# A change to a kernel

A Trainium2 kernel in raw Bass for eight cores. Each change is traced through the code before it is run; then its result is given, and at the end why.

## The inputs

From the reference program:

~~~python
D_MODEL = 1024
BATCH = 8
SEQ = 4096
DEPTH = 2
DEC_BATCH = 8
DEC_SEQ = 32
PAST_LEN = 4096
CHUNK = 64
N_EVEN = (DEPTH + 1) // 2
N_ODD = DEPTH // 2
POOL_GROUPS = 4
POOL_WINDOWS = (2, 4, 8, 16)
POOL_WIDTH = D_MODEL // 2
POOL_GROUP_DIM = POOL_WIDTH // POOL_GROUPS
POOL_HIST = max(POOL_WINDOWS) - 1
ATT_WIDTH = D_MODEL // 2
ATT_HEADS = 8
ATT_HEAD_DIM = ATT_WIDTH // ATT_HEADS
LEFT_CHUNKS = 8
BAND = LEFT_CHUNKS * CHUNK
REL_CLIP = 128
ML_WIDTH = D_MODEL
ML_HEADS = 4
ML_HEAD_DIM = ML_WIDTH // ML_HEADS
EVEN_IN = 2 * POOL_WIDTH + 4 * ATT_WIDTH
ODD_IN = 5 * ML_WIDTH + 2 * ML_HEADS
RMS_EPS = 1e-6
LN_EPS = 1e-6
def setup_inputs(seed: int = 0) -> dict:
    key = jax.random.key(seed)
    ks = jax.random.split(key, 20)
    nrm = jax.random.normal
    f32 = jnp.float32
    cache_rows = min(BAND, PAST_LEN)
    b_i = 0.1 * nrm(ks[16], (N_ODD, ML_HEADS), f32)
    b_f = jnp.linspace(3.0, 6.0, ML_HEADS, dtype=f32)[None, :] + 0.1 * nrm(ks[17], (N_ODD, ML_HEADS), f32)
    return {
        "x_prompt": nrm(ks[0], (BATCH, SEQ, D_MODEL), f32),
        "x_sample": nrm(ks[1], (DEC_BATCH, DEC_SEQ, D_MODEL), f32),
        "cache_pool": nrm(ks[2], (N_EVEN, DEC_BATCH, POOL_HIST, POOL_WIDTH), f32),
        "cache_k": nrm(ks[3], (N_EVEN, DEC_BATCH, cache_rows, ATT_HEADS, ATT_HEAD_DIM), f32),
        "cache_v": nrm(ks[4], (N_EVEN, DEC_BATCH, cache_rows, ATT_HEADS, ATT_HEAD_DIM), f32),
        "state_C": 0.05 * nrm(ks[5], (N_ODD, DEC_BATCH, ML_HEADS, ML_HEAD_DIM, ML_HEAD_DIM), f32),
        "state_n": 0.5 * jnp.abs(nrm(ks[6], (N_ODD, DEC_BATCH, ML_HEADS, ML_HEAD_DIM), f32)),
        "state_m": nrm(ks[7], (N_ODD, DEC_BATCH, ML_HEADS), f32),
        "norm_pre": 1.0 + 0.05 * nrm(ks[8], (DEPTH, D_MODEL), f32),
        "norm_post": 1.0 + 0.05 * nrm(ks[9], (DEPTH, D_MODEL), f32),
        "w_in_even": nrm(ks[10], (N_EVEN, D_MODEL, EVEN_IN), f32) * D_MODEL ** -0.5,
        "w_pool_mix": nrm(ks[11], (N_EVEN, POOL_GROUPS, POOL_GROUP_DIM, POOL_GROUP_DIM), f32) * POOL_GROUP_DIM ** -0.5,
        "pool_scale": 1.0 + 0.1 * nrm(ks[12], (N_EVEN, POOL_WIDTH), f32),
        "rel_bias": 0.5 * nrm(ks[13], (N_EVEN, ATT_HEADS, 2 * REL_CLIP + 1), f32),
        "w_out_even": nrm(ks[14], (N_EVEN, POOL_WIDTH + ATT_WIDTH, D_MODEL), f32) * (POOL_WIDTH + ATT_WIDTH) ** -0.5,
        "w_in_odd": nrm(ks[15], (N_ODD, D_MODEL, ODD_IN), f32) * D_MODEL ** -0.5,
        "b_gate_odd": jnp.concatenate([b_i, b_f], axis=-1),
        "mlstm_norm": 1.0 + 0.05 * nrm(ks[18], (N_ODD, ML_WIDTH), f32),
        "w_out_odd": nrm(ks[19], (N_ODD, ML_WIDTH, D_MODEL), f32) * ML_WIDTH ** -0.5,
    }
~~~

## The kernel

This version passes the check below. Parts that the changes do not touch are left out, as marked.

~~~python
import numpy as np
from contextlib import ExitStack
import concourse.bass as bass
import concourse.mybir as mybir
from concourse.bass_utils import run_bass_kernel_spmd
F32 = mybir.dt.float32
BF16 = mybir.dt.bfloat16
ALU = mybir.AluOpType
AF = mybir.ActivationFunctionType
AX = mybir.AxisListType
D = 1024
T = 4096
NS = 32
NMT = 8
# ... lines 15 to 17 left out
class Sig:
# ... lines 19 to 24 left out
        self.layer = 0
# ... lines 26 to 30 left out
    def tick(self, *key):
        self.n += self.by
        self.marks[self.flat(key)] = self.n
        return self.sem, self.by
    def at(self, *key):
        if "second" not in self.marks:
            return self.sem, 1
        return self.sem, self.marks[self.flat(key)]
    def in_layer(self, layer, *key):
        if "second" not in self.marks:
            return self.sem, 1
        return self.sem, self.marks[(layer,) + self.flat(key)[1:]]
    def now(self):
        return self.sem, self.n
# ... lines 45 to 48 left out
    def wait_ge(self, sem, value):
        if self.met.get(sem.name, 0) < value:
            self.met[sem.name] = value
            self.e.wait_ge(sem, value)
class Banks:
    def __init__(self, marks, ring, layer=0):
        self.marks = marks
        self.layer = layer
        self.size = ring
        self.area = {}
        self.before = {}
# ... lines 60 to 62 left out
        self.before[key] = [self.held[a] for a in areas if a in self.held]
# ... lines 64 to 77 left out
SIGNALS = (
    "pe_hT", "pe_bank", "pe_S", "pe_pv", "pe_attT", "pe_out", "pe_kT", "pe_ro", "pe_upd", "pe_outT",
    "a_sq", "a_h", "a_bank", "a_tanh", "a_exp", "a_e4", "a_post", "a_kT", "a_m", "a_C", "a_hc", "a_ctr",
    "v_const", "v_e4", "v_hT", "v_V", "v_gate", "v_pool", "v_mix", "v_PT", "v_nrm", "v_atk", "v_att", "v_y", "v_res",
    "v_m", "v_wv", "v_S", "v_st", "v_C", "v_out", "v_oT", "v_sg",
# ... lines 83 to 94 stand in the diff
def parts(m, j):
    return [p for p in GROUPS[j] if m or p[0] >= 0]
def groups_of(m):
    return [(hp, j) for hp in range(4) for j in range(5) if parts(m, j)]
def l0_order(banks):
    order = []
    later = []
    def step(*s):
        order.append(s)
# ... lines 104 to 114 left out
        kind = item[0]
# ... lines 116 to 121 left out
        if kind in ("gp", "ga"):
# ... lines 123 to 133 left out
        items = []
# ... lines 135 to 138 left out
        for kind in ("k", "q", "u", "ga", "gp"):
# ... lines 140 to 147 left out
    def spread_pool(m, items):
        at = min(2, len(items))
        items.insert(at, ("call", ("pool", m)))
        for g in range(4):
            at = min(at + (2 if g < 3 else 5), len(items))
            items.insert(at, ("call", ("pooled", m, g)) + ((("hist", m),) if g == 3 and m < NMT - 1 else ()))
    def sample_items():
        items = [("pool_p", NMT - 1, 0), ("s_hT",)] + [("s_feat", kind) for kind in ("q", "k", "u", "ga", "gp")]
        items.append(("call", ("s_cv",)))
# ... lines 157 to 162 stand in the diff
    def round_items(r):
        items = []
        new = in_proj(r + 1) if r + 1 < NMT else []
# ... lines 166 to 183 left out
        if r >= 1:
            first = items.index(("hT", g0 + 3)) + 1 if r + 1 < NMT else 6 if r < NMT else 0
# ... lines 186 to 192 stand in the diff
    for g in (0, 1):
        step("sq", g)
        step("h", g)
# ... lines 196 to 198 left out
    for r in range(-1, NMT):
        items = round_items(r)
# ... lines 201 to 225 left out
            pending.append((r, hp, j))
        while items:
# ... lines 228 to 233 stand in the diff
    step("s_pool")
    for g in range(4):
        step("s_pooled", g)
# ... lines 237 to 240 left out
    items = round_items(NMT)
    for hp in range(4):
# ... lines 243 to 246 left out
        if hp < 3:
            banks.fill(("S", "s", hp + 1, 0), "S")
            step("s_qk", hp + 1)
# ... lines 250 to 255 stand in the diff
    while later:
        passed()
# ... lines 258 to 279 left out
def l1_order(banks):
    order = []
# ... lines 282 to 290 left out
    def put(s):
        kind = s[0]
        if kind in ("hT", "kT", "outT", "ctr", "cin"):
            banks.ring(s)
        elif kind in DENSE and s not in banks.area:
            lead(s)
        elif kind in ("S", "gT"):
            banks.fill(s, "S")
        elif kind == "ro":
            banks.fill(s, "ro")
        elif kind == "upd":
            banks.fill(s, "S" if s[2] % 2 else "upd")
        order.append(s)
        if kind in DENSE:
            passed()
        if kind == "gate":
            for n, name in ((1, "g1"), (2, "g2"), (9, "gT"), (10, "g4")):
                after(n, (name, s[1]))
        elif kind == "k" and s[2] == 1:
            after(1, ("kT", s[1]))
        elif kind == "z":
            after(1, ("zg", s[1], s[2]))
        elif kind == "upd" and s[2] % 2 == 1:
            nxt = pos(s[1]) + 1
            if s[1] != "s" and nxt < len(CHUNKS) and tile_of(CHUNKS[nxt]) == tile_of(s[1]):
                after(1, ("cb", CHUNKS[nxt], s[2] // 2))
        elif kind == "g4" and s[1] != "s" and s[1]:
            for hh in range(4):
                after(1 + hh // 2, ("cb", 4 * s[1], hh))
        elif kind == "out":
            after(1, ("y",) + s[1:])
            if s[2] == 1:
                after(1, ("rms", s[1]))
                after(3, ("res", s[1]))
# ... lines 325 to 327 left out
    def load(n):
        return [("ld", CHUNKS[n])] if n < len(CHUNKS) else []
    def prep(n, what):
        return [(what, CHUNKS[n])] if n < len(CHUNKS) else []
# ... lines 332 to 334 left out
        items = [("k", c, 0), ("k", c, 1), ("o", c, 0)]
# ... lines 336 to 342 left out
    def steps(c, p, pp, items):
# ... lines 344 to 356 left out
        if p is not None:
# ... lines 358 to 371 left out
            out[rest[1]][0].append(("hc", p, 1))
            for k in range(4):
# ... lines 374 to 388 stand in the diff
        items = dense(c, pp)
        at = steps(c, p, pp, items)
        for s in items:
            lead(s)
            for x in at[s][0]:
                put(x)
            put(s)
            for x in at[s][1]:
# ... lines 397 to 404 stand in the diff
            put(("hT", 0))
            order.extend(prep(3, "h") + load(5) + prep(4, "sq"))
            put(("hT", 1))
# ... lines 408 to 446 left out
def build_nc(marks):
    nc = bass.Bass("TRN2", target_bir_lowering=False)
    def din(name, shape):
        return nc.dram_tensor(name, shape, F32, kind="ExternalInput").ap()
    def dout(name, shape):
        return nc.dram_tensor(name, shape, F32, kind="ExternalOutput").ap()
    xp = din("xp", [T, D])
# ... lines 454 to 460 left out
    gpre = din("gpre", [128, 2, 8])
    gpost = din("gpost", [128, 2, D])
# ... lines 463 to 470 left out
    ident = din("ident", [128, 128])
    w1in = din("w1in", [128, 8, 5128])
    w1out = din("w1out", [128, 8, D])
    bgate = din("bgate", [128, 8])
    gmlT = din("gmlT", [128, 8])
    tri = din("tri", [128, 128])
# ... lines 477 to 490 left out
    x1d = nc.dram_tensor("x1d", [T, D], F32, kind="Internal").ap()
    x1sd = nc.dram_tensor("x1sd", [NS, D], F32, kind="Internal").ap()
    with ExitStack() as st:
# ... lines 494 to 502 stand in the diff
            for s in S.values():
                marks[("fence", layer, s.name)] = s.n
                s.layer = layer + 1
        with ExitStack() as st0:
            def sb0(name, shape, dt=F32):
                return st0.enter_context(nc.sbuf_tensor(name, shape, dt))
            def ps0(name, shape, dt=F32):
# ... lines 510 to 525 stand in the diff
            mixedT = sb0("mixedT", [128, 12, 512], BF16)
            ex = sb0("ex", [128, 3, 2, 512], BF16)
            tg = sb0("tg", [128, 2, 512])
            rr = sb0("rr", [128, 512])
            rcp = sb0("rcp", [128, 4, 2])
            atk = sb0("atk", [128, 2, 512], BF16)
# ... lines 532 to 540 stand in the diff
            corr_t = sb0("corr_t", [128, 4, 16])
            twos = sb0("twos", [128, 64], BF16)
            nhalf = sb0("nhalf", [128, 1])
            nb = sb0("nb", [128, 8, 2])
            ms = sb0("ms", [128, 40])
            rs = sb0("rs", [128, 40])
# ... lines 547 to 552 stand in the diff
            uTs = tg[:, 0, 128:320].rearrange("p (g t) -> p g t", g=4)
            qTs = tg[:, 0, 320:384].bitcast(BF16).rearrange("p (g t) -> p g t", g=4)
# ... lines 555 to 573 left out
            gs_all = [(m, hp, j) for m in range(NMT) for hp, j in groups_of(m)]
            ex_slot = {k: n % 3 for n, k in enumerate(gs_all)}
            ex_prev = {k: gs_all[n - 3] if n >= 3 else None for n, k in enumerate(gs_all)}
            def bank(key):
# ... lines 578 to 583 stand in the diff
                if g == 3:
                    return tA[:].rearrange("p a f -> p (a f)")[:, 0:D]
                return xr[:, g % 2, :]
# ... lines 587 to 590 left out
            def pe0(e):
# ... lines 592 to 601 left out
                def feat(key, out, kind, c, rhs):
                    co = W0_COL[kind] + c * 128
# ... lines 604 to 606 left out
                def tok(key, kind, lhs, nt):
                    co = W0_COL[{"kt": "k", "ut": "u"}.get(kind, kind)]
# ... lines 609 to 750 left out
            def act0(e):
# ... lines 752 to 766 left out
                for s in order:
# ... lines 768 to 840 left out
                    elif kind == "kTc":
                        q.wait_ge(*S["pe_hT"].at(s))
                        src = bank(s).bitcast(BF16).rearrange("p (k t) -> p k t", k=8)[:, 0:4, :]
# ... lines 844 to 847 left out
                    elif kind == "s_feat":
                        src = bank(s)[:, 0:4 * NS].rearrange("p (c t) -> p c t", c=4)
# ... lines 850 to 880 left out
            def dve0(e):
# ... lines 882 to 889 left out
                def pooled(m, g, ut, n, first):
                    w = POOLW[g]
                    last = ut[:, g, :]
                    if g < 2:
                        base, lo, k, i = 16 - (w - 1), -(w - 1), 1, 0
                        while k < w:
# ... lines 896 to 901 left out
                            last, base, k, i = tA[:, i % 2, :], 0, 2 * k, i + 1
                        q.wait_ge(*S["v_pool"].now())
                    else:
                        q.wait_ge(*S["g_sum"].at(m, g))
                        last = tB[:, 0 if g == 2 else 1, :]
# ... lines 907 to 935 left out
                    e.tensor_tensor(out=mixedT[:, 4 + hp, 0:NS], in0=pN[:, 0:NS], in1=rrs, op=ALU.mult).then_inc(*S["v_att"].tick("s", hp))
# ... lines 937 to 945 left out
                e.tensor_copy(out=identb[:], in_=identf[:]).then_inc(*S["v_const"].tick("identb"))
# ... lines 947 to 949 left out
                    e.tensor_scalar(out=pscale_t[:], in0=pscale_t[:], scalar1=0.5, scalar2=None, op0=ALU.mult).then_inc(*S["v_const"].tick("pscale"))
# ... lines 951 to 955 left out
                def gate(s):
# ... lines 957 to 969 left out
                def hT_out(key, out, nt, *ev):
                    q.wait_ge(*S["pe_hT"].at(key))
                    src = bank(key).bitcast(BF16).rearrange("p (k t) -> p k t", k=8)[:, :, 0:nt]
# ... lines 973 to 975 left out
                for s in order:
# ... lines 977 to 1013 left out
                    elif kind == "qk":
# ... lines 1015 to 1026 left out
                        e.tensor_tensor(out=x, in0=x, in1=t, op=ALU.mult).then_inc(*S["v_PT"].tick(s[1:]))
                    elif kind == "norm":
                        norm(*s[1:])
                    elif kind == "attT":
# ... lines 1031 to 1033 left out
                            q.wait_ge(*S["pe_out"].at("out", 4 * m - 5, 1))
                        e.tensor_copy(out=mixedT[:, att_chunk(m, hp), :], in_=bank(s).bitcast(BF16)[:, 0:512]).then_inc(*S["v_att"].tick(m, hp))
                        B.emptied(s, S["v_att"], m, hp)
# ... lines 1037 to 1047 stand in the diff
                        y(s[1], s[2], 128 if s[1] != "s" else NS)
                    elif kind == "s_hT":
                        q.wait_ge(*S["v_gate"].now())
                        hT_out(s, hTs[:, :, :], NS, "s")
                    elif kind == "s_feat" and s[1] in ("gp", "ga"):
                        q.wait_ge(*S["a_tanh"].at(s))
                        q.wait_ge(*S["v_nrm"].at("rg", NMT - 2, 3))
                        src = bank(s)[:, 0:4 * NS].rearrange("p (c t) -> p c t", c=4)
                        e.scalar_tensor_tensor(out=gpTs if s[1] == "gp" else gaTs, in0=tgs[:, 0 if s[1] == "gp" else 1, :, :], scalar=1.0, in1=src,
                                               op0=ALU.add, op1=ALU.mult).then_inc(*S["v_gate"].tick(s))
                        B.emptied(s, S["v_gate"], *s)
                    elif kind == "s_tok" and s[1] == "V":
                        q.wait_ge(*S["pe_bank"].at(s))
# ... lines 1061 to 1065 left out
                    elif kind == "s_mix":
                        q.wait_ge(*S["pe_bank"].at(s))
                        q.wait_ge(*S["v_gate"].at("s_feat", "gp"))
                        q.wait_ge(*S["pe_out"].at("out", 4 * NMT - 5, 1))
# ... lines 1070 to 1082 left out
                        e.tensor_tensor(out=x, in0=x, in1=ES[0:NS, h0:h0 + 2, 4, :], op=ALU.mult).then_inc(*S["v_PT"].tick("s", hp))
# ... lines 1084 to 1087 left out
            def pool0(e):
                q = Seq(e)
                def sums(m, g, ut, n):
# ... lines 1091 to 1094 left out
                    last = ut[:, g, :]
# ... lines 1096 to 1100 left out
                    while k < w:
# ... lines 1102 to 1107 left out
                        last, base, k, i = tB[:, i % 2, :], 0, 2 * k, i + 1
# ... lines 1109 to 1127 left out
                for kind in ("V", "k", "q", "u", "ga", "gp"):
                    co = W0_COL[kind]
# ... lines 1130 to 1135 left out
                e.dma_start(out=wmixb[:], in_=wmix).then_inc(*S["d_wmix"].tick(0))
                for s in order:
# ... lines 1138 to 1151 left out
                    elif s[0] == "s_x":
                        q.wait_ge(*S["a_h"].at(4 * NMT - 1))
                        e.dma_start(out=ckb, in_=ck.rearrange("(b p) f -> p b f", p=128)).then_inc(*S["d_ck"].tick(0))
                        rstd("s", NS, 32)
                    elif s[0] == "s_cv":
                        q.wait_ge(*S["pe_pv"].at(NMT - 2, 3, 4))
                        for blk in range(4):
# ... lines 1159 to 1168 stand in the diff
                        sums("s", 3, uTs, NS)
                    elif s[0] == "rms":
                        post("s", NS, 0)
                fence(q, 0)
            def sp0(e):
                q = Seq(e)
                for s in order:
                    kind = s[0]
                    if kind == "ld":
# ... lines 1178 to 1180 left out
                        e.dma_start(out=rows(g), in_=xp[g * 128:(g + 1) * 128, :]).then_inc(*rows_sig(g).tick(g))
                        if g == 0:
                            e.dma_start(out=identf[:], in_=ident).then_inc(*S["d_ident"].tick(0))
                            e.dma_start(out=gpre_t[:], in_=gpre).then_inc(*S["d_gpre"].tick(0))
                    if kind == "V" and s[1] == 0 and s[2] == 0:
                        for dst, src in ((pscale_t[:], pscale), (corr_t[:], corr), (gpost_t[:], gpost[:, 0, :])):
                            e.dma_start(out=dst, in_=src).then_inc(*S["d_const"].tick("all"))
                        e.dma_start(out=nb[:], in_=biasT[:, :, 2, 0:2]).then_inc(*S["d_small"].tick(0))
                        e.dma_start(out=maskf, in_=mask5[:, 0:5:4, :]).then_inc(*S["d_mask"].tick(0))
                        q.wait_ge(*S["d_wV"].at(0))
                        for p in range(2):
                            e.dma_start(out=biasf[:, 4 * p:4 * p + 4, :, :], in_=biasT[:, 4 * p:4 * p + 4, 0:2, :]).then_inc(*S["d_bias"].tick(p))
                    elif kind == "V" and s[1] == NMT - 1:
                        j = s[2]
                        q.wait_ge(*S["a_bank"].at(s))
                        e.dma_start(out=o_v_p[j * 128:(j + 1) * 128, :], in_=ostg[:, 0, :]).then_inc(*S["d_o0"].tick("v", j))
                    elif kind == "kt":
                        j = s[2]
                        q.wait_ge(*S["a_bank"].at(s))
                        e.dma_start(out=o_k_p[j * 128:(j + 1) * 128, :], in_=ostg[:, 1, :]).then_inc(*S["d_o1"].tick("k", j))
                    elif kind == "pool_p":
                        q.wait_ge(*S["a_bank"].at(s))
# ... lines 1203 to 1220 stand in the diff
                        q.wait_ge(*S["pe_bank"].at("pool_p", NMT - 1, 0))
                        e.dma_start(out=tA[0:15, 0, 0:512], in_=cpool).then_inc(*S["d_bias"].tick("cpool"))
                        e.dma_start(out=biasS_sb, in_=biasS.rearrange("p h d q -> p (h d q)")).then_inc(*S["d_bias"].tick("s"))
                    elif kind == "s_tok":
                        which = s[1]
                        q.wait_ge(*S["a_bank"].at(s))
                        if which == "ut":
                            e.dma_start(out=o_pool_s, in_=ostg[17:32, 0, :]).then_inc(*S["d_o0"].tick("pool_s"))
                        elif which == "kt":
                            e.dma_start(out=o_k_s, in_=ostg[0:NS, 1, :]).then_inc(*S["d_o1"].tick("k_s"))
                        else:
                            e.dma_start(out=o_v_s, in_=ostg[0:NS, 0, :]).then_inc(*S["d_o0"].tick("v_s"))
                    elif kind == "res":
                        q.wait_ge(*S["v_res"].at("s"))
                        e.dma_start(out=x1sd, in_=xr[0:NS, 0, :]).then_inc(*S["d_x1s"].tick("out"))
# ... lines 1236 to 1243 left out
        with ExitStack() as st1:
            def sb1(name, shape, dt=F32):
# ... lines 1246 to 1256 stand in the diff
            ktok = sb1("ktok", [128, 3, D], BF16)
            kT = sb1("kT1", [128, 2, 8, 128], BF16)
# ... lines 1259 to 1266 left out
            outm = sb1("outm", [128, D], BF16)
            outT = sb1("outT", [128, 8, 128], BF16)
            xq = sb1("xq1", [128, 2, D])
# ... lines 1270 to 1279 stand in the diff
            mall = sb1("mall", [4, 2, 5])
            Mt = sb1("Mt", [4, 4])
# ... lines 1282 to 1285 left out
            bgc = sb1("bgc", [36, 1])
# ... lines 1287 to 1308 left out
            def sl2(c):
                return pos(c) % 2
# ... lines 1311 to 1318 left out
            def par(r):
                return 1 if r == "s" else r % 2
            def pe1(e):
# ... lines 1322 to 1331 left out
                def project(s, half):
                    kind = s[0]
                    if half == 0:
# ... lines 1335 to 1344 stand in the diff
                            out, lhs, rhs = ring(s)[:, 0:n], W1["q"][:, kc, s[2] * 128:(s[2] + 1) * 128], hT[:, kc, 0:n]
                        elif kind == "gate":
                            n = 4 * 128 if s[1] != "s" else NS
                            out, lhs, rhs = ring(s)[0:36, 0:n], Wg[:, kc, :], hT[:, kc, 0:n]
                        else:
                            nt = rows_of(s[1])
                            t0 = in_tile(s[1]) * 128
                            lhs = outT[:, kc, 0:nt] if kind == "out" else hT[:, kc, t0:t0 + nt]
                            out, rhs = ring(s)[0:nt, :], W1[kind][:, kc, s[2] * 512:(s[2] + 1) * 512]
# ... lines 1354 to 1360 stand in the diff
                        project(s[1], 0)
                    elif kind in ("q", "gate", "k", "v", "o", "z", "out"):
# ... lines 1363 to 1371 left out
                    elif kind == "gT":
# ... lines 1373 to 1382 left out
                        e.matmul(out=pS[:, 32:32 + nj], lhsT=ones4[:, :], rhs=ddg[:].rearrange("p j h -> p (j h)")[:, 0:nj], start=True,
                                 stop=True).then_inc(*S["pe_S"].tick(s))
# ... lines 1385 to 1423 left out
                    elif kind == "cin":
# ... lines 1425 to 1434 left out
                        i.then_inc(*S["pe_bank"].tick(s))
                    elif kind == "ctr":
# ... lines 1437 to 1446 left out
                        i.then_inc(*S["pe_bank"].tick(s))
                fence(q, 1)
            def act1(e):
                q = Seq(e)
                def from_bank(key, out, src, scale=1.0):
                    q.wait_ge(*S["pe_bank"].at(key))
                    e.activation(out=out, in_=src, func=AF.Copy, scale=scale).then_inc(*S["a_bank"].tick(key))
                    B1.emptied(key, S["a_bank"], *key)
                for s in order1:
                    kind = s[0]
# ... lines 1457 to 1463 stand in the diff
                                     accum_out=ms[0:nt, pos(c):pos(c) + 1]).then_inc(*S["a_sq"].tick("l1", c))
                    elif kind == "h":
# ... lines 1466 to 1468 left out
                        if back(c, 2) is not None:
                            q.wait_ge(*S["pe_hT"].at("hT", back(c, 2)))
                        e.activation(out=h[0:nt, sl2(c), :], in_=xr[0:nt, sl2(c), :], func=AF.Copy, scale=rs[0:nt, pos(c):pos(c) + 1]).then_inc(*S["a_h"].tick("l1", c))
# ... lines 1472 to 1543 left out
                    elif kind == "out":
                        c, hf = s[1:]
                        nt = rows_of(c)
                        q.wait_ge(*S["pe_bank"].at(s))
                        q.wait_ge(*S["a_sq"].now())
                        q.wait_ge(*S["a_post"].now())
                        e.activation(out=junk[0:nt, 0:512], in_=ring(s)[0:nt, :], func=AF.Square, scale=1.0 / 32.0,
                                     accum_out=pms[0:nt, sl2(c), hf:hf + 1]).then_inc(*S["a_post"].tick("l1", c, hf))
                    elif kind == "ctr":
                        which, n = s[1:]
                        q.wait_ge(*S["pe_bank"].at(s))
# ... lines 1555 to 1563 left out
            def dve1(e):
                q = Seq(e)
# ... lines 1566 to 1578 stand in the diff
                        t0 = in_tile(c) * 128
                        q.wait_ge(*S["pe_hT"].at(s))
                        scaled_T(s, S["v_hT"], hT[:, :, t0:t0 + nt], nt, gpre_t[:, 1, :], "l1", c)
                    elif kind == "g1":
                        r = s[1]
                        n = 512 if r != "s" else NS
                        q.wait_ge(*S["pe_bank"].at("gate", r))
                        if tile_before(r) is not None:
                            q.wait_ge(*S["pe_S"].at("gT", tile_before(r)))
                        e.tensor_scalar(out=AC[:, 0, 0:n], in0=ring(("gate", r))[32:36, 0:n], scalar1=bgc[32:36, :], scalar2=None,
                                        op0=ALU.add).then_inc(*S["v_m"].tick("ig", r))
# ... lines 1590 to 1717 left out
                    elif kind == "outT":
# ... lines 1719 to 1722 left out
                        if back(c, 1) is not None:
                            q.wait_ge(*S["pe_bank"].at("out", back(c, 1), 1))
# ... lines 1725 to 1734 left out
                    elif kind == "res":
# ... lines 1736 to 1740 left out
                        q.wait_ge(*S["d_xq%d" % sl2(c)].at("l1", c))
                        e.scalar_tensor_tensor(out=x, in0=ysb[0:nt, :], scalar=prs[0:nt, sl2(c), 1:2], in1=x, op0=ALU.mult,
                                               op1=ALU.add).then_inc(*S["v_res"].tick("l1", c))
                    elif kind == "y":
                        c, hf = s[1:]
# ... lines 1746 to 1751 stand in the diff
                                        op=ALU.mult).then_inc(*S["v_y"].tick("l1", c, hf))
                        B1.emptied(key, S["v_y"], "l1", c, hf)
                    elif kind == "cin":
                        n = s[1]
                        q.wait_ge(*S["pe_bank"].at(s))
# ... lines 1757 to 1762 left out
            def pool1(e):
# ... lines 1764 to 1768 left out
                e.dma_start(out=Wg[:, :, 0:4], in_=w1in[:, :, 5124:5128]).then_inc(*S["d_w1g"].tick(0))
                e.dma_start(out=Wg[:, :, 32:36], in_=w1in[:, :, 5120:5124]).then_inc(*S["d_w1g"].tick(1))
                e.memset(mall[:, 0, 0:1], 0.0).then_inc(*S["g_set"].tick("m"))
                for s in order1:
# ... lines 1773 to 1788 left out
                    elif kind == "rms":
# ... lines 1790 to 1794 left out
                        e.tensor_tensor(out=a, in0=pms[0:nt, sl2(c), 0:1], in1=pms[0:nt, sl2(c), 1:2], op=ALU.add).then_inc(*S["g_prs"].tick("sum1", c))
                        q.wait_ge(*S["g_prs"].now())
                        e.tensor_scalar(out=a, in0=a, scalar1=EPS, scalar2=None, op0=ALU.add).then_inc(*S["g_prs"].tick("eps1", c))
                        q.wait_ge(*S["g_prs"].now())
# ... lines 1799 to 1811 stand in the diff
                fence(q, 1)
            def sp1(e):
                q = Seq(e)
                for s in order1:
                    kind = s[0]
                    if kind == "ld":
# ... lines 1818 to 1837 stand in the diff
                        if back(c, 2) is not None:
# ... lines 1839 to 1844 stand in the diff
                        c = s[1]
                        nt = rows_of(c)
                        q.wait_ge(*S["v_res"].at("l1", c))
                        dst = ys if c == "s" else yp[c * 128:(c + 1) * 128, :]
                        e.dma_start(out=dst, in_=xq[0:nt, sl2(c), :]).then_inc(*S["d_y%d" % sl2(c)].tick("l1", c))
                    elif kind == "ctr":
# ... lines 1851 to 1856 left out
                        else:
                            e.dma_start(out=on.rearrange("h (c k) -> (h c) k", c=2), in_=ctr[0:8, 0, 0:128]).then_inc(*S["d_ctr0"].tick(which, n))
                            m_at = mall[:, 1, 1:2] if which == "s" else mall[:, (NMT - 1) % 2, 4:5]
                            q.wait_ge(*S["v_m"].at("m", "s" if which == "s" else NMT - 1))
# ... lines 1861 to 1895 left out
def kernel(x_prompt, x_sample, cache_pool, cache_k, cache_v, state_C, state_n, state_m,
# ... lines 1897 to 1906 left out
    tri = np.triu(np.ones((128, 128), np.float32))
# ... lines 1908 to 1941 left out
~~~

## The check

Each version is built for the chip and then run in the instruction-level simulator with its race detector on. The run must end, and the outputs must be finite and agree with the reference within bounds. A version can fail by a data race, a semaphore race, a deadlock, NaN or inf, wrong values, a read of memory that it has not written, or a refusal by the build. The simulator fills memory that was never written with NaN and refuses most reads of bytes that still belong to an earlier tile.

## Change 1, to the kernel above

~~~diff
--- before.py
+++ after.py
@@ -83,12 +83,13 @@
     "g_set", "g_rs", "g_sum", "g_u", "g_res", "g_prs", "g_ln", "g_zero",
 )
 LOADS = (
-    "d_ident", "d_gpre", "d_const", "d_x0", "d_x1", "d_xq0", "d_xq1", "d_y0", "d_y1", "d_o0", "d_o1", "d_bias", "d_mask", "d_small", "d_wmix",
+    "d_ident", "d_gpre", "d_const", "d_x0", "d_x1", "d_xq0", "d_xq1", "d_xq2", "d_xq3", "d_y0", "d_y1", "d_y2", "d_y3", "d_o0", "d_o1", "d_bias", "d_mask", "d_small", "d_wmix",
     "d_wV", "d_wk", "d_wu", "d_wq", "d_wgp", "d_wga", "d_wout", "d_ck", "d_cv", "d_x1s",
     "d_c1", "d_x10", "d_x11", "d_ctr0", "d_ctr1", "d_n", "d_w1g", "d_w1k", "d_w1o", "d_w1z", "d_w1v", "d_w1q", "d_w1out",
 )
 W0_COL = {"u": 0, "q": 512, "k": 1024, "V": 1536, "gp": 2048, "ga": 2560}
 EARLY_W1 = ("k", "o", "z")
+LATE_W1 = ("q", "v", "out")
 W1_COL = {"q": 0, "k": 1024, "v": 2048, "o": 3072, "z": 4096}
 GROUPS = (((0, 0, 4),), ((-1, 0, 4),), ((-2, 0, 3), (3, 3, 4)), ((-3, 0, 2), (2, 2, 4)), ((-4, 0, 1), (1, 1, 4)))
 TABLED = ((0, 2, 1), None, (2, 4, 0), (1, 4, 0), (0, 3, 0))
@@ -157,6 +158,7 @@
         items += [("s_tok", kind) for kind in ("ut", "kt", "V")]
         items.append(("call", ("early_w1",)))
         items += [("kTc", blk) for blk in range(4)]
+        items.append(("call", ("x1_0",)))
         spread_pool(NMT - 1, items)
         items.insert(items.index(("call", ("pooled", NMT - 1, 3))) + 1, ("call", ("s_ld",)))
         return items
@@ -186,7 +188,12 @@
             last = items.index(("mix", r, 0)) if r < NMT else 0
             for j in range(3, -1, -1):
                 g = 4 * (r - 1) + j
-                items[first + (last - first) * j // 4:first + (last - first) * j // 4] = [("call", ("xq", g)), ("out", g, 0), ("out", g, 1)]
+                loads = (("xq", g),)
+                if r == NMT - 1:
+                    loads = tuple(("xq", x) for x in range(g, g + 4)) if j == 0 else (("xq", g + 1),) if j == 3 else ()
+                elif r == NMT:
+                    loads = tuple(("xq", x) for x in range(g + 1, g + 4)) if j == 0 else ()
+                items[first + (last - first) * j // 4:first + (last - first) * j // 4] = [("call",) + loads, ("out", g, 0), ("out", g, 1)]
         return items
     for g in range(4):
         step("ld", g)
@@ -228,6 +235,7 @@
             take()
     while pending:
         pv(banks, order, later, *pending.pop(0))
+    step("late_w1", "q")
     step("s_es")
     banks.ring(("s_cpool",))
     step("s_cpool")
@@ -250,6 +258,7 @@
         if hp == 1:
             banks.ring(("s_mix",))
             step("s_mix")
+    step("late_w1", "v")
     for hf in range(2):
         banks.ring(("out", "s", hf))
         order.append(("out", "s", hf))
@@ -374,15 +383,10 @@
                 i, h = spots[k * len(spots) // 4]
                 out[i][h].append(("upd", p, 4 + k))
         return out
-    for n in (0, 1):
-        order.extend(load(n))
-    for n in (0, 1):
-        order.extend(prep(n, "sq") + prep(n, "h"))
-    order.extend(load(2))
+    order.extend(prep(0, "sq") + prep(0, "h") + load(2))
     order.append(("in_s",))
-    for i in range(5):
-        put(("cin", i))
     put(("hT", "s"))
+    order.extend(prep(1, "sq") + prep(1, "h"))
     prev = [None, None]
     for c in CHUNKS:
         p, pp = prev
@@ -397,8 +401,12 @@
                 put(x)
             if c == "s" and s == ("k", c, 0):
                 order.extend(prep(2, "sq") + prep(2, "h") + load(3) + load(4))
+                order.append(("consts",))
             if c == "s" and s == ("o", c, 0):
                 order.extend(prep(3, "sq"))
+            if c == "s" and s == ("z", c, 1):
+                for i in range(5):
+                    put(("cin", i))
         if c == "s":
             for hh in range(4):
                 order.append(("cb", "s", hh))
@@ -494,9 +502,16 @@
         S = {n: Sig(nc, st, n, marks) for n in SIGNALS}
         S.update({n: Sig(nc, st, n, marks, 16) for n in LOADS})
         WA = st.enter_context(nc.sbuf_tensor("WA", [128, 24576], BF16))
+        WB = st.enter_context(nc.sbuf_tensor("WB", [128, 24672], BF16))
+        xr = st.enter_context(nc.sbuf_tensor("xr", [128, 2, D], F32))
+        identf = st.enter_context(nc.sbuf_tensor("identf", [128, 128], F32))
+        identb = st.enter_context(nc.sbuf_tensor("identb", [128, 128], BF16))
+        gpre_t = st.enter_context(nc.sbuf_tensor("gpre_t", [128, 2, 8], F32))
+        W1 = {kind: WA[:, n * 8192:(n + 1) * 8192].rearrange("p (k f) -> p k f", k=8) for n, kind in enumerate(EARLY_W1)}
+        W1.update({kind: WB[:, n * 8192:(n + 1) * 8192].rearrange("p (k f) -> p k f", k=8) for n, kind in enumerate(LATE_W1)})
         def fence(q, layer):
             for s in S.values():
-                if layer == 0 and s.name in ["d_w1" + kind for kind in EARLY_W1]:
+                if layer == 0 and s.name in ["d_x1s"] + ["d_w1" + kind for kind in EARLY_W1 + LATE_W1]:
                     continue
                 q.wait_ge(s.sem, marks.get(("fence", layer, s.name), 0))
         def close(layer):
@@ -510,16 +525,15 @@
                 return st0.enter_context(nc.psum_tensor(name, shape, dt))
             W0 = WA[:].rearrange("p (k f) -> p k f", k=8)
             W0out = sb0("W0out", [128, 8, D], BF16)
-            E4 = sb0("E4", [128, 8, 4, 128], BF16)
-            kR = sb0("kR", [128, 4, 12, 128], BF16)
-            Vr = sb0("Vr", [128, 12, 8, 65], BF16)
-            qT = sb0("qT", [128, 2, 4, 512], BF16)
-            xr = sb0("xr", [128, 2, D])
+            E4 = WB[:, 0:4096].rearrange("p (h d q) -> p h d q", h=8, d=4)
+            qT = WB[:, 4096:8192].rearrange("p (m c t) -> p m c t", m=2, c=4)
+            kR = WB[:, 8192:14336].rearrange("p (c b t) -> p c b t", c=4, b=12)
+            Vr = WB[:, 14336:20576].rearrange("p (b h d) -> p b h d", b=12, h=8)
+            gaK = WB[:, 20576:24672].rearrange("p (m c t) -> p m c t", m=2, c=4)
             h = sb0("h", [128, 2, D], BF16)
             hT = sb0("hT", [128, 8, 512], BF16)
             uT = sb0("uT", [128, 4, 528])
             gpT = sb0("gpT", [128, 4, 512], BF16)
-            gaK = sb0("gaK", [128, 2, 4, 512], BF16)
             pooledT = sb0("pooledT", [128, 4, 512], BF16)
             tA = sb0("tA", [128, 2, 528])
             tB = sb0("tB", [128, 2, 528])
@@ -532,9 +546,6 @@
             ysb = sb0("ysb", [128, D])
             xq = sb0("xq", [128, 2, D])
             junk = sb0("junk", [128, D], BF16)
-            identf = sb0("identf", [128, 128])
-            identb = sb0("identb", [128, 128], BF16)
-            gpre_t = sb0("gpre_t", [128, 2, 8])
             gpost_t = sb0("gpost_t", [128, D])
             wmixb = sb0("wmixb", [128, 4, 128], BF16)
             pscale_t = sb0("pscale_t", [128, 4])
@@ -547,6 +558,7 @@
             pms = sb0("pms", [128, 2, 2])
             prs = sb0("prs", [128, 2, 2])
             ostg = sb0("ostg", [128, 2, 512])
+            xqx = hT[:].rearrange("p k t -> p (k t)").bitcast(F32).rearrange("p (a f) -> p a f", a=2)
             biasf = xq[:].rearrange("p a (h d q) -> p (a h) d q", d=2, q=128)
             maskf = ysb[:, 0:256].rearrange("p (d q) -> p d q", d=2)
             hTs = tg[:, 0, 0:128].bitcast(BF16).rearrange("p (k t) -> p k t", k=8)
@@ -578,6 +590,10 @@
                 return pD[:, B.area[key][0], :]
             def att_chunk(m, hp):
                 return 4 + 4 * (m % 2) + hp
+            def res_at(g):
+                return g % 2 if g < 4 * NMT - 8 else g % 4
+            def res_rows(g):
+                return xq[:, res_at(g), :] if res_at(g) < 2 else xqx[:, res_at(g) - 2, :]
             def rows(g):
                 if g == 2:
                     return ostg[:].rearrange("p a f -> p (a f)")
@@ -1037,11 +1053,11 @@
                     elif kind == "res":
                         g = s[1]
                         nt, par = (128, g % 2) if g != "s" else (NS, 0)
-                        x = xq[:, par, :] if g != "s" else xr[0:NS, 0, :]
+                        x = res_rows(g) if g != "s" else xr[0:NS, 0, :]
                         q.wait_ge(*S["g_prs"].at(g))
                         q.wait_ge(*S["v_y"].at(g, 1))
                         if g != "s":
-                            q.wait_ge(*S["d_xq%d" % par].at(g))
+                            q.wait_ge(*S["d_xq%d" % res_at(g)].at(g))
                         e.scalar_tensor_tensor(out=x, in0=ysb[0:nt, :], scalar=prs[0:nt, par, 1:2], in1=x, op0=ALU.mult,
                                                op1=ALU.add).then_inc(*S["v_res"].tick(g))
                     elif kind == "y":
@@ -1159,10 +1175,18 @@
                             e.dma_start(out=Vr[:, 8 + blk, :, 0:64], in_=cv[blk * 128:(blk + 1) * 128, :].rearrange("p (h d) -> p h d", d=64)).then_inc(*S["d_cv"].tick(0))
                     elif s[0] == "early_w1":
                         q.wait_ge(*S["pe_bank"].at("s_tok", "V"))
-                        for n, kind in enumerate(EARLY_W1):
-                            co = W1_COL[kind]
-                            e.dma_start(out=WA[:, n * 8192:(n + 1) * 8192].rearrange("p (k f) -> p k f", k=8),
-                                        in_=w1in[:, :, co:co + 1024]).then_inc(*S["d_w1" + kind].tick(0))
+                        for kind in EARLY_W1:
+                            e.dma_start(out=W1[kind], in_=w1in[:, :, W1_COL[kind]:W1_COL[kind] + D]).then_inc(*S["d_w1" + kind].tick(0))
+                    elif s == ("late_w1", "q"):
+                        q.wait_ge(*S["pe_S"].at(gs_all[-1]))
+                        q.wait_ge(*S["v_PT"].at(gs_all[-1]))
+                        e.dma_start(out=W1["q"], in_=w1in[:, :, W1_COL["q"]:W1_COL["q"] + D]).then_inc(*S["d_w1q"].tick(0))
+                    elif s == ("late_w1", "v"):
+                        q.wait_ge(*S["pe_pv"].at("s", 3))
+                        q.wait_ge(*S["v_att"].at("s", 3))
+                        q.wait_ge(*S["v_mix"].at("s"))
+                        e.dma_start(out=W1["v"], in_=w1in[:, :, W1_COL["v"]:W1_COL["v"] + D]).then_inc(*S["d_w1v"].tick(0))
+                        e.dma_start(out=W1["out"], in_=w1out).then_inc(*S["d_w1out"].tick(0))
                     elif s[0] == "s_pool":
                         sums("s", 2, uTs, NS)
                     elif s == ("s_pooled", 2):
@@ -1203,18 +1227,24 @@
                         e.dma_start(out=o_pool_p, in_=ostg[0:15, 0, :]).then_inc(*S["d_o0"].tick("pool_p"))
                     elif kind == "xq":
                         g = s[1]
-                        if g >= 2:
-                            q.wait_ge(*S["d_y%d" % (g % 2)].at(g - 2))
+                        if g < 2:
+                            q.wait_ge(*S["a_e4"].at(7))
+                        elif g in (4 * NMT - 6, 4 * NMT - 5):
+                            q.wait_ge(*S["pe_bank"].at("gp", NMT - 1, 3))
                         else:
-                            q.wait_ge(*S["a_e4"].at(7))
-                        e.dma_start(out=xq[:, g % 2, :], in_=xp[g * 128:(g + 1) * 128, :]).then_inc(*S["d_xq%d" % (g % 2)].tick(g))
+                            q.wait_ge(*S["d_y%d" % res_at(g)].at(g - 2 if g < 4 * NMT - 4 else g - 4))
+                        e.dma_start(out=res_rows(g), in_=xp[g * 128:(g + 1) * 128, :]).then_inc(*S["d_xq%d" % res_at(g)].tick(g))
                     elif kind == "res" and s[1] != "s":
                         g = s[1]
                         q.wait_ge(*S["v_res"].at(g))
-                        e.dma_start(out=x1d[g * 128:(g + 1) * 128, :], in_=xq[:, g % 2, :]).then_inc(*S["d_y%d" % (g % 2)].tick(g))
+                        e.dma_start(out=x1d[g * 128:(g + 1) * 128, :], in_=res_rows(g)).then_inc(*S["d_y%d" % res_at(g)].tick(g))
                     elif kind == "s_x":
                         q.wait_ge(*S["a_h"].at(4 * NMT - 2))
                         e.dma_start(out=xr[0:NS, 0, :], in_=xs).then_inc(*S["d_x0"].tick("s"))
+                    elif kind == "x1_0":
+                        q.wait_ge(*S["pe_hT"].at("kTc", 3))
+                        q.wait_ge(*S["d_y0"].at(0))
+                        e.dma_start(out=xr[:, 1, :], in_=x1d[0:128, :]).then_inc(*S["d_x11"].tick(0))
                     elif kind == "s_ld":
                         q.wait_ge(*S["v_pool"].at(NMT - 1, 3))
                         q.wait_ge(*S["g_sum"].at(NMT - 1, 3))
@@ -1246,11 +1276,7 @@
                 return st1.enter_context(nc.sbuf_tensor(name, shape, dt))
             def ps1(name, shape, dt=F32):
                 return st1.enter_context(nc.psum_tensor(name, shape, dt))
-            W1 = {kind: WA[:, n * 8192:(n + 1) * 8192].rearrange("p (k f) -> p k f", k=8) for n, kind in enumerate(EARLY_W1)}
-            W1late = sb1("W1late", [128, 3, 8, D], BF16)
-            W1.update({kind: W1late[:, n, :, :] for n, kind in enumerate(("q", "v", "out"))})
             Wg = sb1("Wg", [128, 8, 36], BF16)
-            xr = sb1("xr1", [128, 2, D])
             h = sb1("h1", [128, 2, D], BF16)
             hT = sb1("hT1", [128, 8, 512], BF16)
             qT = sb1("qT1", [128, 8, 512], BF16)
@@ -1270,10 +1296,7 @@
             ysb = sb1("ysb1", [128, D])
             junk = sb1("junk1", [128, D], BF16)
             gpost_t = sb1("gpost1_t", [128, D])
-            identf = sb1("identf1", [128, 128])
-            identb = sb1("identb1", [128, 128], BF16)
             tri_t = sb1("tri_t", [128, 128])
-            gpre_t = sb1("gpre1_t", [128, 2, 8])
             gml_t = sb1("gml_t", [128, 8])
             AC = sb1("AC", [4, 2, 512])
             Bt = sb1("Bt", [4, 512])
@@ -1335,10 +1358,10 @@
                         need_free(s)
                         if kind == "out":
                             q.wait_ge(*S["v_oT"].at(s[1]))
-                            q.wait_ge(*S["d_w1out"].at(0))
+                            q.wait_ge(*S["d_w1out"].in_layer(0, 0))
                         else:
                             q.wait_ge(*S["v_hT"].at("l1", tile_chunks(s[1])[-1] if kind in ("q", "gate") else s[1]))
-                            q.wait_ge(*(S["d_w1g"].at(1) if kind == "gate" else S["d_w1" + kind].in_layer(0, 0) if kind in EARLY_W1 else S["d_w1" + kind].at(0)))
+                            q.wait_ge(*(S["d_w1g"].at(1) if kind == "gate" else S["d_w1" + kind].in_layer(0, 0)))
                     for kc in range(4 * half, 4 * half + 4):
                         if kind == "q":
                             n = 4 * 128 if s[1] != "s" else NS
@@ -1354,7 +1377,6 @@
                         i = e.matmul(out=out, lhsT=lhs, rhs=rhs, start=kc == 0, stop=kc == 7)
                     if half == 1:
                         i.then_inc(*S["pe_bank"].tick(s))
-                q.wait_ge(*S["v_const"].at("identb1"))
                 for s in order1:
                     kind = s[0]
                     if kind == "lead":
@@ -1457,7 +1479,8 @@
                     if kind == "sq":
                         c = s[1]
                         nt = rows_of(c)
-                        q.wait_ge(*S["d_x1%d" % sl2(c)].at(c))
+                        if c not in ("s", 0):
+                            q.wait_ge(*S["d_x1%d" % sl2(c)].at(c))
                         q.wait_ge(*S["a_sq"].now())
                         q.wait_ge(*S["a_post"].now())
                         e.activation(out=junk[0:nt, :], in_=xr[0:nt, sl2(c), :], func=AF.Square, scale=1.0 / 32.0,
@@ -1566,13 +1589,12 @@
                 def scaled_T(key, sig, out, nt, gain, *ev):
                     e.tensor_tensor(out=out, in0=ring8(key, nt), in1=gain.unsqueeze(2).to_broadcast([128, 8, nt]), op=ALU.mult).then_inc(*sig.tick(*ev))
                     B1.emptied(key, sig, *ev)
-                q.wait_ge(*S["d_c1"].at("ident"))
-                e.tensor_copy(out=identb[:], in_=identf[:]).then_inc(*S["v_const"].tick("identb1"))
-                q.wait_ge(*S["d_c1"].at("consts"))
-                e.tensor_scalar(out=bgc[0:4, :], in0=bgc[0:4, :], scalar1=-1.0, scalar2=None, op0=ALU.mult).then_inc(*S["v_const"].tick("nbf"))
-                e.tensor_scalar(out=gml_t[:], in0=gml_t[:], scalar1=0.25, scalar2=None, op0=ALU.mult).then_inc(*S["v_const"].tick("gml"))
                 for s in order1:
                     kind = s[0]
+                    if kind == "consts":
+                        q.wait_ge(*S["d_c1"].at("consts"))
+                        e.tensor_scalar(out=bgc[0:4, :], in0=bgc[0:4, :], scalar1=-1.0, scalar2=None, op0=ALU.mult).then_inc(*S["v_const"].tick("nbf"))
+                        e.tensor_scalar(out=gml_t[:], in0=gml_t[:], scalar1=0.25, scalar2=None, op0=ALU.mult).then_inc(*S["v_const"].tick("gml"))
                     if kind == "hT":
                         c = s[1]
                         nt = rows_of(c)
@@ -1746,6 +1768,7 @@
                         nt = rows_of(c)
                         key = ("out", c, hf)
                         q.wait_ge(*S["a_post"].at("l1", c, hf))
+                        q.wait_ge(*S["d_c1"].at("gpost"))
                         if back(c, 1) is not None:
                             q.wait_ge(*S["v_res"].at("l1", back(c, 1)))
                         e.tensor_tensor(out=ysb[0:nt, hf * 512:(hf + 1) * 512], in0=ring(key)[0:nt, :], in1=gpost_t[0:nt, hf * 512:(hf + 1) * 512],
@@ -1799,13 +1822,6 @@
                         if back(c, 2) is not None:
                             q.wait_ge(*S["v_res"].at("l1", back(c, 2)))
                         e.tensor_tensor(out=b, in0=a, in1=nhalf[0:nt, :], op=ALU.pow).then_inc(*S["g_prs"].tick("l1", c))
-                    elif kind == "in_s":
-                        q.wait_ge(*S["d_ctr0"].at("in"))
-                        q.wait_ge(*S["d_x10"].at("s"))
-                        q.wait_ge(*S["d_x11"].at(0))
-                        for kind in ("q", "v"):
-                            e.dma_start(out=W1[kind], in_=w1in[:, :, W1_COL[kind]:W1_COL[kind] + D]).then_inc(*S["d_w1" + kind].tick(0))
-                        e.dma_start(out=W1["out"], in_=w1out).then_inc(*S["d_w1out"].tick(0))
                     elif kind == "zero":
                         q.wait_ge(*S["pe_bank"].at("ctr", "s", 4))
                         e.memset(Cf[:], 0.0).then_inc(*S["g_zero"].tick(0))
@@ -1818,20 +1834,16 @@
                         c = s[1]
                         if back(c, 2) is not None:
                             q.wait_ge(*S["a_h"].at("l1", back(c, 2)))
-                        src, nt = (x1sd, NS) if c == "s" else (x1d[c * 128:(c + 1) * 128, :], 128)
-                        e.dma_start(out=xr[0:nt, sl2(c), :], in_=src).then_inc(*S["d_x1%d" % sl2(c)].tick(c))
-                        if c == 0:
-                            e.dma_start(out=identf[:], in_=ident).then_inc(*S["d_c1"].tick("ident"))
-                            q.wait_ge(*S["d_c1"].now())
-                            for n, (dst, src) in enumerate(((gpre_t[:], gpre), (gpost_t[:], gpost[:, 1, :]), (tri_t[:], tri), (gml_t[:], gmlT),
-                                                            (bgc[0:4, :], bgate[0:1, 4:8].rearrange("a k -> k a")),
-                                                            (bgc[32:36, :], bgate[0:1, 0:4].rearrange("a k -> k a")))):
-                                e.dma_start(out=dst, in_=src).then_inc(*S["d_c1"].tick("consts"))
+                        e.dma_start(out=xr[:, sl2(c), :], in_=x1d[c * 128:(c + 1) * 128, :]).then_inc(*S["d_x1%d" % sl2(c)].tick(c))
                     elif kind == "in_s":
+                        for dst, src in ((bgc[0:4, :], bgate[0:1, 4:8].rearrange("a k -> k a")), (bgc[32:36, :], bgate[0:1, 0:4].rearrange("a k -> k a")),
+                                         (gml_t[:], gmlT), (tri_t[:], tri)):
+                            e.dma_start(out=dst, in_=src).then_inc(*S["d_c1"].tick("consts"))
                         for hh in range(4):
                             e.dma_start(out=sCf[:, 2 * hh:2 * hh + 2, :], in_=sC[hh].rearrange("(vb p) k -> p vb k", p=128)).then_inc(*S["d_ctr0"].tick("in"))
                         e.dma_start(out=snf, in_=sn.rearrange("h (c k) -> (h c) k", c=2)).then_inc(*S["d_ctr0"].tick("in"))
                         e.dma_start(out=mall[:, 1, 0:1], in_=sm).then_inc(*S["d_n"].tick("sm"))
+                        e.dma_start(out=gpost_t[:], in_=gpost[:, 1, :]).then_inc(*S["d_c1"].tick("gpost"))
                     elif kind == "xq":
                         c = s[1]
                         nt = rows_of(c)
@@ -1839,6 +1851,8 @@
                             q.wait_ge(*S["d_y%d" % sl2(c)].at("l1", back(c, 2)))
                         else:
                             q.wait_ge(*S["pe_bank"].at("cin", 4))
+                        if c == "s":
+                            q.wait_ge(*S["d_x1s"].in_layer(0, "out"))
                         src = x1sd if c == "s" else x1d[c * 128:(c + 1) * 128, :]
                         e.dma_start(out=xq[0:nt, sl2(c), :], in_=src).then_inc(*S["d_xq%d" % sl2(c)].tick("l1", c))
                     elif kind == "res":
~~~

### Trace

1. Hunks in order.
 - Semaphores d_xq2/3 and d_y2/3 are added, plus `LATE_W1`.
 - Order: new steps x1_0, late_w1 q and v, regrouped xq calls, and a layer-1 prologue without `load(0)`, `load(1)`, with `consts` and a later `cin`.
 - Memory: WB, xr, identf, identb, gpre_t span both layers; E4, qT, kR, Vr, gaK become views of WB; xqx is a view of hT.
 - `fence` skips d_x1s and all d_w1*.
 - Layer 0: residual rows in four slots; Pool loads W1 q/v/out; SP loads x1 chunk 0.
 - Layer 1: identity copy and loads removed; `sq` waits dropped for "s" and 0; d_c1 now carries "consts" then "gpost"; `xq` "s" waits on d_x1s.

2. WB layout. E4 is 8*4*128 = 4096, qT 4096, kR 6144 (to 14336), Vr 12*8*65 = 6240 (to 20576), gaK 4096 (to 24672). The sum equals the WB width. W1 q takes 0–8192, v 8192–16384, out 16384–24576, all inside.

3. Does the q load overwrite live bytes? It covers exactly E4 and qT. Pool waits `pe_S` and `v_PT` at `gs_all[-1]` = (7,3,4), the last score group and last table multiply. DVE's `qk` step ticks `v_PT` for each group, so that v_PT mark should exist. The sample path uses qTs (in tg) and ES. Closed by those two waits.

4. The v and out loads cover kR, Vr and most of gaK. Pool waits `pe_pv` ("s",3), `v_att` ("s",3) and `v_mix` "s", the last sample steps on PE and DVE before the output projection. Output projection reads mixedT and W0out, outside WB. PE then takes `in_layer(0, 0)` on each d_w1 semaphore, which replaces the fence. No gap appears in the printed lines.

5. Residual slots. `res_at` is g%2 for g<24, then g%4: 24→0, 25→1, 26→2, 27→3, 28→0, 31→3. Waits: xq 2 on d_y0 at 0; xq 24 on d_y0 at 22; 26 and 27 on `pe_bank` ("gp",7,3); 28 on d_y0 at 24; 31 on d_y3 at 27. Each slot's previous store is awaited. Round 7 issues xq 24–27 at j=0 and 28 at j=3 (g=27); round 8 issues 29–31 at g=28. Every load is issued once.

6. xqx is 8*512 BF16 = 8 KiB, two rows of 1024 F32. Could an earlier item still read hT after gp? `pool_p` is the first sample item and SP processes it before the xq call, waiting `a_bank` for it; the V and kt entries wait likewise. Whether biasS_sb or other sample views lie in hT is in left-out lines.

7. x1_0 writes xr[:,1,:] after kTc 3 and after `d_y0` at 0 has reached its count, so x1d rows 0–127 have landed. ACT in layer 1 reads slot 1 without its own wait; d_x11 is not skipped by the fence, so layer 0's fence covers it.

8. Slot 0 for "s". Layer 0's `res` leaves the rows in xr[0:32,0,:], and the v_res fence orders ACT's read. SP's last transfer there is `e.dma_start(out=x1sd, in_=xr[0:NS, 0, :])`, incrementing d_x1s. When is that read known to be over? The old fence awaited d_x1s; the new one skips it.

9. Next writer of those bytes: `order.extend(prep(0, "sq") + prep(0, "h") + load(2))`. With "s" at position 0 and 0 at position 1, `CHUNKS[2]` is chunk 1, slot 0. SP waits `S["a_h"].at("l1", back(c, 2))`, that is a_h of "s", then issues `e.dma_start(out=xr[:, sl2(c), :], ...)`. ACT's `h` for "s" depends on v_res and the statistics, not on d_x1s. The only printed wait on d_x1s is in `xq` "s", a different step, after cin 4. The load that overwrites xr[0:32,0,:] is thus unordered with the store still reading it.

10. Does the SP queue order them? The Trainium skill's DMA page states that nothing orders DMAs across the 16 engines and that the completion semaphore is the ordering available; within one queue of one engine a later data descriptor's completion proves only earlier reads finished. Store and load have 32 and 128 rows, so the same partition need not be on the same engine. The race stands: a DMA read against a DMA write on 32 partitions × 4 KiB.

11. d_c1. SP's in_s issues four transfers under "consts" (mark 64), then sC, sn and sm on other semaphores, then gpost on d_c1 (mark 80), with no wait between. DVE waits for 64. Can gpost contribute? The same page says completions of two in-flight DMAs sharing a semaphore mix, so fewer than 64 increments from consts plus some from gpost can meet it. The removed code had `q.wait_ge(*S["d_c1"].now())` between its ident and consts groups. This is a semaphore race. The `y` wait for 80 is the total and is sound.

12. Other removed reads: identb and gpre_t are written in layer 0, and gpre_t holds both layers' gains. Dropping the identb1 wait on PE is therefore covered by the fence. `consts` precedes g1 if gate follows ("k","s",0); that part of `dense` is left out.

13. Ranking. On SP, load(2) is issued before in_s, so the unordered overwrite of xr slot 0 is met before the d_c1 transfers exist. Both faults hold on every schedule as missing orderings. The forecast is a data race first, between the x1sd store and the chunk 1 load; the semaphore race on d_c1 is the second candidate.

Verdict before the run: it fails with a data race (chance of passing: 8 in 100).

### Result

The version failed with a data race.

~~~text
RaceCondition: Single-core race (core 0)
WRITE(xr) without proper synchronization with prior op READ(xr) that updates s_d_x1s to 16, but this WRITE only waited on s_d_x1s >= 0. Both are SDMA packets (numbered per (queue, engine) ring, over the whole run, in the order their producers registered them): prior is packets on HWDGE queue of SP (qSPDynamicHW) engines 0,1,2,3,4,5,6,7,8,9,10,11,12,13,14,15 (#121 on engine 0); current is packets on HWDGE queue of SP (qSPDynamicHW) engines 0,1,2,3,4,5,6,7,8,9,10,11,12,13,14,15 (#122 on engine 0): the two DMAs spray these bytes over their engines differently (or the simulator does not know which [cut]
Prior Instruction I-9199 :  SP DMACopy out=[dt.float32@x1sd_set:[[1024, 32], [1, 1024]]] in=[dt.float32@xr_set:[[2048, 32], [1, 1024]]] queue=qSPDynamicHW mode=Copy oob_is_err=True cce_op=AluOpType.bypass single_packet=False ant_dge_precooked=True  update:S[s_d_x1s]+=16
Current Instruction I-21124 :  SP DMACopy out=[dt.float32@xr_set:[[2048, 128], [1, 1024]]] in=[dt.float32@x1d_set+131072:[[1024, 128], [1, 1024]]] queue=qSPDynamicHW mode=Copy oob_is_err=True cce_op=AluOpType.bypass single_packet=False ant_dge_precooked=True  update:S[s_d_x10]+=16
~~~

## Trying a fix

Steps 8 to 10 hold: I-9199 is the 32-row `x1sd` store reading `xr` slot 0, and I-21124 is the chunk 1 load (offset 131072) writing it. SP must await `d_x1s` first. Step 11's `d_c1` slip also needs SP to await "consts" before gpost.

~~~diff
--- before.py
+++ after.py
@@ -1835,4 +1835,5 @@
                         if back(c, 2) is not None:
                             q.wait_ge(*S["a_h"].at("l1", back(c, 2)))
+                        q.wait_ge(*S["d_x1s"].in_layer(0, "out"))
                         e.dma_start(out=xr[:, sl2(c), :], in_=x1d[c * 128:(c + 1) * 128, :]).then_inc(*S["d_x1%d" % sl2(c)].tick(c))
                     elif kind == "in_s":
@@ -1844,4 +1845,5 @@
                         e.dma_start(out=snf, in_=sn.rearrange("h (c k) -> (h c) k", c=2)).then_inc(*S["d_ctr0"].tick("in"))
                         e.dma_start(out=mall[:, 1, 0:1], in_=sm).then_inc(*S["d_n"].tick("sm"))
+                        q.wait_ge(*S["d_c1"].at("consts"))
                         e.dma_start(out=gpost_t[:], in_=gpost[:, 1, :]).then_inc(*S["d_c1"].tick("gpost"))
                     elif kind == "xq":
~~~

The first load of layer 1 now starts after the store's 16 increments, and gpost's increments follow the 64 that DVE counts. Both waits are for transfers that SP issued earlier, so neither closes a cycle, and no memory is added. The main risk is another fault hidden in left-out lines, such as a reader of `tri_t` that relied on the removed early waits. The printed orderings otherwise look complete, so a pass is likely. Chance of passing: 82 in 100.

The patched version deadlocked.

~~~text
DeadlockException: Deadlock detected!
simulate(): machine quiescent with 5 timeline(s) still parked — deadlock:
  Core 0: PE waits for DVE, DVE waits for PE.
  Core 0: PE is stuck at I-9373 (EventSemaphore, just before kernel.py:1453): s_v_gate (Sem126) is 67 and must be >= 68. DVE I-17382 (TensorScalarPtr, kernel.py:1684) would add 1, but comes 5 instructions after I-17377, where DVE is stuck; 64 more instructions would add to it.
  Core 0: DVE is stuck at I-17377 (EventSemaphore, just before kernel.py:1781): s_pe_bank (Sem101) is 249 and must be >= 250. PE I-9377 (Matmult, kernel.py:1453) would add 1, but comes 4 instructions after I-9373, where PE is stuck; 415 more instructions would add to it.
[cut]
~~~

### A second try, on top of the first

The reported race no longer appears; a fault that it hid shows. The cut message has PE short of `s_v_gate` 68 (it is 67), before I-9377. DVE is short of `s_pe_bank` 250 (249), which I-9377 supplies, and its own +1 for `v_gate`, I-17382, comes later. The order explains it: `put(("z", "s", 1))` defers `zg` by `after(1, ...)` to the next dense step, but change 1 puts all five `cin` between. PE's `cin` likely reuses the ring bank that `zg` must empty, while DVE, in order, stands at `cin` before `zg`. The wait is circular. A repair needs `cin` where no bank awaits a deferred reader. Right after `("k", "s", 0)` the printed `put` has deferred nothing for that key, and `cin` still follows the prologue and `consts`. Moving only `cin` keeps the deferral of `zg` everywhere.

~~~diff
--- before.py
+++ after.py
@@ -403,9 +403,8 @@
                 order.extend(prep(2, "sq") + prep(2, "h") + load(3) + load(4))
                 order.append(("consts",))
+                for i in range(5):
+                    put(("cin", i))
             if c == "s" and s == ("o", c, 0):
                 order.extend(prep(3, "sq"))
-            if c == "s" and s == ("z", c, 1):
-                for i in range(5):
-                    put(("cin", i))
         if c == "s":
             for hh in range(4):
~~~

At the new place no `zg` is pending, so PE should find each ring bank emptied by a step already behind it in the order, and the cycle is gone. SP issued the state loads in `in_s`, ahead of it. `cin` still precedes `cb` of "s" and `xq`. The risks are the ring's rotation and the lifetimes of `sCf` and `snf` in left-out lines, or a further race that the deadlock hid. They leave a pass likely. Chance of passing: 77 in 100.

The patched version passed the check.

The runs confirm the wait on `d_x1s` and the new place of `cin`; the patched version was not run on a chip. It cures both reported faults. The wait before gpost has no test of its own. That transfer now starts after the "consts" ones land, and `cin` no longer runs behind the `o` and `z` projections of "s". The first forecast's "The printed orderings otherwise look complete" is false: `zg` stood behind `cin`. The ring reuse was a guess at left-out lines, marked "likely"; that I-17382 belongs to `zg` rests on left-out lines too.

## Why change 1 failed

The rule rests on the DMA page of the Trainium skill: nothing orders DMAs across the engines, so where the shared bytes may ride different engines in the two, a DMA that overwrites what an earlier one reads may be issued only once the first one is known to have finished reading, as by a wait for its completion semaphore. Within one ring a later packet's write does come after an earlier packet's read, but the message says that the store and the load may spray these bytes over their engines differently. Before the change, the fence's wait on `d_x1s` protected these rows. ACT's reads, which SP awaits through `a_h`, say nothing of the store's. Whether the load would overtake the store on a chip was not run.

The deadlock has its own rule: where each engine takes its steps in one order, a step that needs a bank must not stand before the step that empties it if the engine that empties the bank waits for the first step on its way there. Before the change, `cin` stood in the prologue, ahead of the first `z`.

The trace in hindsight. The forecast was right, and steps 8 to 10 decided it.
- Step 1, "all d_w1*": `d_w1g` stays in the fence; the six skipped are k, o, z, q, v, out. Its "later `cin`" is listed, but no step follows it to the deferred `zg`, so the deadlock was missed.
- Step 4, "on each d_w1 semaphore": the gate waits `S["d_w1g"].at(1)`.
- Step 9, "The only printed wait on d_x1s": `fence(q, 1)` also waits on it, too late to help.

Steps 6 (sample items' place) and 12 (`dense`) rested on left-out lines. Step 11's second fault recounts correctly: 64 for "consts", 80 with "gpost". No run reported it. In the patched version SP waits for the 64 before it issues gpost, so gpost's increments come after those that DVE counts.

To carry over. When a buffer becomes shared between phases and a semaphore is taken out of the fence between them, look for each DMA still reading that buffer and the printed wait on its semaphore before the next write. When a step moves within a shared order, look for deferred steps that it now precedes and whose bank it may need.
